# Order and placement of the 31-tap depthwise convolution on the Vector engine: channel blocks taken in pairs, with earlier tap slots

A Trainium2 kernel in raw Bass, reviewed for correctness before it was run.

## The reference

~~~python
import math
import jax, jax.numpy as jnp
from jax import lax
import numpy as np
D_MODEL = 1024
BATCH = 1
SEQ = 512
DEPTH = 1
SG_WIDTH = 512
SG_GROUPS = 8
SG_GROUP_DIM = SG_WIDTH // SG_GROUPS
CHUNK = 128
CV_WIDTH = 512
CV_KERNEL = 31
SB_HEADS = 8
SB_HEAD_DIM = 64
SB_WIDTH = SB_HEADS * SB_HEAD_DIM
Q_BLOCK = 128
N_BRANCH = 3
D_FF = 2816
FFN_KERNEL = 3
IN_COLS = 2 * SG_WIDTH + 2 * CV_WIDTH + 3 * SB_WIDTH + N_BRANCH * D_MODEL
EPS = 1e-6
def rms_norm(x, g):
    xf = x.astype(jnp.float32)
    y = xf * lax.rsqrt(jnp.mean(xf * xf, axis=-1, keepdims=True) + EPS)
    return (y * g.astype(jnp.float32)).astype(x.dtype)
def layer_norm(x, g, b):
    xf = x.astype(jnp.float32)
    mu = jnp.mean(xf, axis=-1, keepdims=True)
    xc = xf - mu
    y = xc * lax.rsqrt(jnp.mean(xc * xc, axis=-1, keepdims=True) + EPS)
    return (y * g.astype(jnp.float32) + b.astype(jnp.float32)).astype(x.dtype)
def causal_depthwise_conv(x, w, b):
    k_width, ch = w.shape
    y = lax.conv_general_dilated(
        x, w[:, None, :].astype(x.dtype), window_strides=(1,), padding=[(k_width - 1, 0)],
        dimension_numbers=("NWC", "WIO", "NWC"), feature_group_count=ch)
    return y + b.astype(x.dtype)
def chunked_spatial_gating(v, w_s, b_s):
    bsz, t, _ = v.shape
    vc = v.reshape(bsz, t // CHUNK, CHUNK, SG_GROUPS, SG_GROUP_DIM)
    tril = jnp.tril(jnp.ones((CHUNK, CHUNK), dtype=bool))
    w_m = jnp.where(tril[None], w_s, jnp.zeros_like(w_s)).astype(v.dtype)
    out = jnp.einsum("gts,bcsgd->bctgd", w_m, vc) + b_s.T.astype(v.dtype)[:, :, None]
    return out.reshape(bsz, t, SG_WIDTH)
def stick_breaking_attention(q, k, v):
    bsz, t, h, dh = q.shape
    q = q.transpose(0, 2, 1, 3)
    k = k.transpose(0, 2, 1, 3)
    v = v.transpose(0, 2, 1, 3)
    scale = 1.0 / math.sqrt(dh)
    outs = []
    for i in range(t // Q_BLOCK):
        ctx = (i + 1) * Q_BLOCK
        q_blk = q[:, :, i * Q_BLOCK:ctx]
        z = jnp.einsum("bhqd,bhkd->bhqk", q_blk, k[:, :, :ctx]).astype(jnp.float32) * scale
        q_pos = i * Q_BLOCK + jnp.arange(Q_BLOCK)
        k_pos = jnp.arange(ctx)
        mask = k_pos[None, :] < q_pos[:, None]
        log_1m_beta = jnp.where(mask, jax.nn.log_sigmoid(-z), 0.0)
        cs = lax.cumsum(log_1m_beta, axis=3)
        log_a = jax.nn.log_sigmoid(z) + (cs[..., -1:] - cs)
        a = jnp.where(mask, jnp.exp(log_a), 0.0)
        outs.append(jnp.einsum("bhqk,bhkd->bhqd", a.astype(v.dtype), v[:, :, :ctx]))
    o = jnp.concatenate(outs, axis=2)
    return o.transpose(0, 2, 1, 3).reshape(bsz, t, h * dh)
def first_inputs(seed: int = 0) -> dict:
    key = jax.random.key(seed)
    ks = jax.random.split(key, 24)
    f32 = jnp.float32
    L, D = DEPTH, D_MODEL
    def nrm(k, shape, scale):
        return jax.random.normal(k, shape, f32) * scale
    return {
        "x": jax.random.normal(ks[0], (BATCH, SEQ, D), f32),
        "ln1_g": 1.0 + nrm(ks[1], (L, D), 0.05),
        "w_in": nrm(ks[2], (L, D, IN_COLS), D ** -0.5),
        "b_gate": nrm(ks[3], (L, N_BRANCH, D), 0.1),
        "sg_ln_g": 1.0 + nrm(ks[4], (L, SG_WIDTH), 0.05),
        "sg_ln_b": nrm(ks[5], (L, SG_WIDTH), 0.05),
        "sg_w": nrm(ks[6], (L, SG_GROUPS, CHUNK, CHUNK), CHUNK ** -0.5),
        "sg_b": 1.0 + nrm(ks[7], (L, SG_GROUPS, CHUNK), 0.1),
        "w_a_out": nrm(ks[8], (L, SG_WIDTH, D), SG_WIDTH ** -0.5),
        "cv_w": nrm(ks[9], (L, CV_KERNEL, CV_WIDTH), CV_KERNEL ** -0.5),
        "cv_b": nrm(ks[10], (L, CV_WIDTH), 0.05),
        "cv_ln_g": 1.0 + nrm(ks[11], (L, CV_WIDTH), 0.05),
        "cv_ln_b": nrm(ks[12], (L, CV_WIDTH), 0.05),
        "w_b_out": nrm(ks[13], (L, CV_WIDTH, D), CV_WIDTH ** -0.5),
        "q_norm_g": 1.0 + nrm(ks[14], (L, SB_HEAD_DIM), 0.05),
        "k_norm_g": 1.0 + nrm(ks[15], (L, SB_HEAD_DIM), 0.05),
        "w_c_out": nrm(ks[16], (L, SB_WIDTH, D), SB_WIDTH ** -0.5),
        "w_out": nrm(ks[17], (L, D, D), D ** -0.5),
        "ln2_g": 1.0 + nrm(ks[18], (L, D), 0.05),
        "w_up": nrm(ks[19], (L, D, 2 * D_FF), D ** -0.5),
        "ffn_conv_w": nrm(ks[20], (L, FFN_KERNEL, 2 * D_FF), FFN_KERNEL ** -0.5),
        "ffn_conv_b": nrm(ks[21], (L, 2 * D_FF), 0.05),
        "w_down": nrm(ks[22], (L, D_FF, D), D_FF ** -0.5),
    }
def first_block(x, ln1_g, w_in, b_gate, sg_ln_g, sg_ln_b, sg_w, sg_b, w_a_out,
              cv_w, cv_b, cv_ln_g, cv_ln_b, w_b_out, q_norm_g, k_norm_g, w_c_out,
              w_out, ln2_g, w_up, ffn_conv_w, ffn_conv_b, w_down):
    bsz, t, d = x.shape
    split_at = np.cumsum([2 * SG_WIDTH, 2 * CV_WIDTH, 3 * SB_WIDTH]).tolist()
    for l in range(DEPTH):
        h = rms_norm(x, ln1_g[l])
        z = h @ w_in[l]
        z_a, z_b, z_c, z_g = jnp.split(z, split_at, axis=-1)
        a = jax.nn.gelu(z_a)
        u, v = jnp.split(a, 2, axis=-1)
        v = layer_norm(v, sg_ln_g[l], sg_ln_b[l])
        y_a = (u * chunked_spatial_gating(v, sg_w[l], sg_b[l])) @ w_a_out[l]
        p, g_lin = jnp.split(z_b, 2, axis=-1)
        c = p * jax.nn.sigmoid(g_lin)
        c = causal_depthwise_conv(c, cv_w[l], cv_b[l])
        c = jax.nn.silu(layer_norm(c, cv_ln_g[l], cv_ln_b[l]))
        y_b = c @ w_b_out[l]
        q, k, vv = jnp.split(z_c, 3, axis=-1)
        q = rms_norm(q.reshape(bsz, t, SB_HEADS, SB_HEAD_DIM), q_norm_g[l])
        k = rms_norm(k.reshape(bsz, t, SB_HEADS, SB_HEAD_DIM), k_norm_g[l])
        vv = vv.reshape(bsz, t, SB_HEADS, SB_HEAD_DIM)
        y_c = stick_breaking_attention(q, k, vv) @ w_c_out[l]
        gates = jax.nn.sigmoid(z_g.reshape(bsz, t, N_BRANCH, d) + b_gate[l].astype(z_g.dtype))
        merged = gates[:, :, 0] * y_a + gates[:, :, 1] * y_b + gates[:, :, 2] * y_c
        x = x + merged @ w_out[l]
        h2 = rms_norm(x, ln2_g[l])
        up = causal_depthwise_conv(h2 @ w_up[l], ffn_conv_w[l], ffn_conv_b[l])
        gate, val = jnp.split(up, 2, axis=-1)
        x = x + (jax.nn.silu(gate) * val) @ w_down[l]
    return x
D_RNN = 1024
N_RNN_BLOCKS = 8
RNN_BLOCK = D_RNN // N_RNN_BLOCKS
CONV_WIDTH = 4
LRU_C = 8.0
HEAD_DIM = 64
N_Q_HEADS = 16
N_KV_HEADS = 4
Q_PER_KV = N_Q_HEADS // N_KV_HEADS
D_ATTN = N_Q_HEADS * HEAD_DIM
D_KV = N_KV_HEADS * HEAD_DIM
WINDOW = 128
BLOCK = 128
ROPE_DIM = HEAD_DIM // 4
ROPE_THETA = 500000.0
NORM_EPS = 1e-6
OFF_RNN_X = 0
OFF_RNN_G = OFF_RNN_X + D_RNN
OFF_Q = OFF_RNN_G + D_RNN
OFF_K = OFF_Q + D_ATTN
OFF_V = OFF_K + D_KV
OFF_ATTN_G = OFF_V + D_KV
OFF_MERGE_R = OFF_ATTN_G + D_ATTN
OFF_MERGE_A = OFF_MERGE_R + D_MODEL
D_IN = OFF_MERGE_A + D_MODEL
def rms_norm_2(x, g):
    xf = x.astype(jnp.float32)
    y = xf * lax.rsqrt(jnp.mean(xf * xf, axis=-1, keepdims=True) + NORM_EPS)
    return (y * g.astype(jnp.float32)).astype(x.dtype)
def causal_depthwise_conv_2(u, w, b):
    C = u.shape[-1]
    y = lax.conv_general_dilated(
        u, w.astype(u.dtype)[:, None, :], window_strides=(1,),
        padding=[(CONV_WIDTH - 1, 0)], dimension_numbers=("NWC", "WIO", "NWC"),
        feature_group_count=C)
    return y + b.astype(u.dtype)
def block_diag_linear(u, w, b):
    B, S, _ = u.shape
    ub = u.reshape(B, S, N_RNN_BLOCKS, RNN_BLOCK)
    y = jnp.einsum("bsnc,ncd->bsnd", ub, w.astype(u.dtype))
    return y.reshape(B, S, D_RNN) + b.astype(u.dtype)
def rg_lru(u, w_a, b_a, w_x, b_x, lam):
    r = jax.nn.sigmoid(block_diag_linear(u, w_a, b_a).astype(jnp.float32))
    i = jax.nn.sigmoid(block_diag_linear(u, w_x, b_x).astype(jnp.float32))
    log_a = -LRU_C * r * jax.nn.softplus(-lam.astype(jnp.float32))
    a = jnp.exp(log_a)
    b = jnp.sqrt(-jnp.expm1(2.0 * log_a)) * (i * u.astype(jnp.float32))
    def combine(c1, c2):
        a1, b1 = c1
        a2, b2 = c2
        return a1 * a2, a2 * b1 + b2
    _, h = lax.associative_scan(combine, (a, b), axis=1)
    return h.astype(u.dtype)
def rope_tables(seq_len):
    pos = jnp.arange(seq_len, dtype=jnp.float32)
    inv_freq = ROPE_THETA ** (-jnp.arange(0, ROPE_DIM, 2, dtype=jnp.float32) / ROPE_DIM)
    ang = pos[:, None] * inv_freq[None, :]
    return jnp.cos(ang)[:, None, :], jnp.sin(ang)[:, None, :]
def apply_partial_rope(t, cos, sin):
    half = ROPE_DIM // 2
    c = cos.astype(t.dtype)
    s = sin.astype(t.dtype)
    t1 = t[..., :half]
    t2 = t[..., half:ROPE_DIM]
    rot = jnp.concatenate([t1 * c - t2 * s, t2 * c + t1 * s], axis=-1)
    return jnp.concatenate([rot, t[..., ROPE_DIM:]], axis=-1)
def sliding_window_attention_with_sinks(q, k, v, sinks):
    B, S, _, _ = q.shape
    nb = S // BLOCK
    qb = q.reshape(B, nb, BLOCK, N_KV_HEADS, Q_PER_KV, HEAD_DIM)
    kb = k.reshape(B, nb, BLOCK, N_KV_HEADS, HEAD_DIM)
    vb = v.reshape(B, nb, BLOCK, N_KV_HEADS, HEAD_DIM)
    zeros = jnp.zeros_like(kb[:, :1])
    kw = jnp.concatenate([jnp.concatenate([zeros, kb[:, :-1]], axis=1), kb], axis=2)
    vw = jnp.concatenate([jnp.concatenate([zeros, vb[:, :-1]], axis=1), vb], axis=2)
    scale = 1.0 / math.sqrt(HEAD_DIM)
    scores = jnp.einsum("bnqkgd,bnjkd->bnkgqj", qb, kw).astype(jnp.float32) * scale
    blk = jnp.arange(nb)[:, None, None]
    q_abs = blk * BLOCK + jnp.arange(BLOCK)[None, :, None]
    k_abs = (blk - 1) * BLOCK + jnp.arange(2 * BLOCK)[None, None, :]
    valid = (k_abs <= q_abs) & (q_abs - k_abs < WINDOW) & (k_abs >= 0)
    scores = jnp.where(valid[None, :, None, None, :, :], scores, -jnp.inf)
    sink = sinks.astype(jnp.float32).reshape(N_KV_HEADS, Q_PER_KV)[None, None, :, :, None]
    m = jnp.maximum(jnp.max(scores, axis=-1), sink)
    p = jnp.exp(scores - m[..., None])
    denom = jnp.sum(p, axis=-1) + jnp.exp(sink - m)
    probs = (p / denom[..., None]).astype(v.dtype)
    out = jnp.einsum("bnkgqj,bnjkd->bnqkgd", probs, vw)
    return out.reshape(B, S, D_ATTN)
def second_inputs(seed: int = 0) -> dict:
    key = jax.random.key(seed)
    ks = jax.random.split(key, 17)
    f32 = jnp.float32
    x = jax.random.normal(ks[0], (BATCH, SEQ, D_MODEL), f32)
    norm_g = 1.0 + 0.02 * jax.random.normal(ks[1], (DEPTH, D_MODEL), f32)
    w_in = jax.random.normal(ks[2], (DEPTH, D_MODEL, D_IN), f32) * D_MODEL ** -0.5
    conv_w = jax.random.normal(ks[3], (DEPTH, CONV_WIDTH, D_RNN), f32) * CONV_WIDTH ** -0.5
    conv_b = 0.02 * jax.random.normal(ks[4], (DEPTH, D_RNN), f32)
    lru_w_a = jax.random.normal(ks[5], (DEPTH, N_RNN_BLOCKS, RNN_BLOCK, RNN_BLOCK), f32) * RNN_BLOCK ** -0.5
    lru_b_a = 0.02 * jax.random.normal(ks[6], (DEPTH, D_RNN), f32)
    lru_w_x = jax.random.normal(ks[7], (DEPTH, N_RNN_BLOCKS, RNN_BLOCK, RNN_BLOCK), f32) * RNN_BLOCK ** -0.5
    lru_b_x = 0.02 * jax.random.normal(ks[8], (DEPTH, D_RNN), f32)
    a0 = jax.random.uniform(ks[9], (DEPTH, D_RNN), f32, 0.9, 0.999)
    lru_lambda = jnp.log(a0) - jnp.log1p(-a0)
    attn_sinks = 0.5 * jax.random.normal(ks[10], (DEPTH, N_Q_HEADS), f32)
    w_rnn_out = jax.random.normal(ks[11], (DEPTH, D_RNN, D_MODEL), f32) * D_RNN ** -0.5
    w_attn_out = jax.random.normal(ks[12], (DEPTH, D_ATTN, D_MODEL), f32) * D_ATTN ** -0.5
    w_o = jax.random.normal(ks[13], (DEPTH, D_MODEL, D_MODEL), f32) * D_MODEL ** -0.5
    final_norm_g = 1.0 + 0.02 * jax.random.normal(ks[14], (D_MODEL,), f32)
    return {"x": x, "norm_g": norm_g, "w_in": w_in, "conv_w": conv_w, "conv_b": conv_b,
            "lru_w_a": lru_w_a, "lru_b_a": lru_b_a, "lru_w_x": lru_w_x, "lru_b_x": lru_b_x,
            "lru_lambda": lru_lambda, "attn_sinks": attn_sinks, "w_rnn_out": w_rnn_out,
            "w_attn_out": w_attn_out, "w_o": w_o, "final_norm_g": final_norm_g}
def second_block(x, norm_g, w_in, conv_w, conv_b, lru_w_a, lru_b_a, lru_w_x, lru_b_x,
              lru_lambda, attn_sinks, w_rnn_out, w_attn_out, w_o, final_norm_g):
    B, S, _ = x.shape
    cos, sin = rope_tables(S)
    for l in range(DEPTH):
        h = rms_norm_2(x, norm_g[l])
        proj = jnp.einsum("bsd,de->bse", h, w_in[l])
        u = proj[..., OFF_RNN_X:OFF_RNN_G]
        g_rnn = proj[..., OFF_RNN_G:OFF_Q]
        q = proj[..., OFF_Q:OFF_K].reshape(B, S, N_Q_HEADS, HEAD_DIM)
        k = proj[..., OFF_K:OFF_V].reshape(B, S, N_KV_HEADS, HEAD_DIM)
        v = proj[..., OFF_V:OFF_ATTN_G].reshape(B, S, N_KV_HEADS, HEAD_DIM)
        g_attn = proj[..., OFF_ATTN_G:OFF_MERGE_R]
        m_rnn = proj[..., OFF_MERGE_R:OFF_MERGE_A]
        m_attn = proj[..., OFF_MERGE_A:D_IN]
        u = causal_depthwise_conv_2(u, conv_w[l], conv_b[l])
        y_rnn = rg_lru(u, lru_w_a[l], lru_b_a[l], lru_w_x[l], lru_b_x[l], lru_lambda[l]) * jax.nn.silu(g_rnn)
        q = apply_partial_rope(q, cos, sin)
        k = apply_partial_rope(k, cos, sin)
        y_attn = sliding_window_attention_with_sinks(q, k, v, attn_sinks[l]) * jax.nn.silu(g_attn)
        merged = (jax.nn.sigmoid(m_rnn) * jnp.einsum("bsr,rd->bsd", y_rnn, w_rnn_out[l])
                  + jax.nn.sigmoid(m_attn) * jnp.einsum("bsa,ad->bsd", y_attn, w_attn_out[l]))
        x = x + jnp.einsum("bsd,de->bse", merged, w_o[l])
    return rms_norm_2(x, final_norm_g)
def setup_inputs(seed=0):
    out = dict(first_inputs(seed))
    for name, value in second_inputs(seed + 1).items():
        if name != "x":
            out[name + "_2"] = value
    return out
def reference(
    x, ln1_g, w_in, b_gate, sg_ln_g, sg_ln_b, sg_w, sg_b, w_a_out, cv_w, cv_b, cv_ln_g, cv_ln_b,
    w_b_out, q_norm_g, k_norm_g, w_c_out, w_out, ln2_g, w_up, ffn_conv_w, ffn_conv_b, w_down,
    norm_g_2, w_in_2, conv_w_2, conv_b_2, lru_w_a_2, lru_b_a_2, lru_w_x_2, lru_b_x_2,
    lru_lambda_2, attn_sinks_2, w_rnn_out_2, w_attn_out_2, w_o_2, final_norm_g_2,
):
    x = first_block(
        x, ln1_g, w_in, b_gate, sg_ln_g, sg_ln_b, sg_w, sg_b, w_a_out, cv_w, cv_b, cv_ln_g,
        cv_ln_b, w_b_out, q_norm_g, k_norm_g, w_c_out, w_out, ln2_g, w_up, ffn_conv_w,
        ffn_conv_b, w_down,
    )
    return second_block(
        x, norm_g_2, w_in_2, conv_w_2, conv_b_2, lru_w_a_2, lru_b_a_2, lru_w_x_2, lru_b_x_2,
        lru_lambda_2, attn_sinks_2, w_rnn_out_2, w_attn_out_2, w_o_2, final_norm_g_2,
    )
_drawn_inputs = setup_inputs
def setup_inputs(seed=0):
    import zlib
    import numpy as np
    out = dict(_drawn_inputs(seed))
    spreads = {}
    factors = {'sg_ln_g': 4.952,
     'sg_ln_b': 4.713,
     'cv_ln_g': 2.93,
     'cv_ln_b': 3.515,
     'q_norm_g': 7.554,
     'k_norm_g': 7.9,
     'norm_g_2': 8.0,
     'conv_b_2': 5.558,
     'lru_b_a_2': 42.343,
     'lru_b_x_2': 35.286,
     'attn_sinks_2': 38.72,
     'final_norm_g_2': 8.086}
    for name, (base, spread) in spreads.items():
        noise = np.random.default_rng([zlib.crc32(name.encode()), seed]).standard_normal(out[name].shape)
        drawn = base * np.exp(spread * noise) if base else spread * noise
        out[name] = __import__('jax').numpy.asarray(drawn.astype(out[name].dtype))
    for name, factor in factors.items():
        out[name] = (out[name] * factor).astype(out[name].dtype)
    return out
~~~

## The kernel before

This version passed the check below.

Parts that the change does not touch are left out, as marked.

~~~python
import math
from contextlib import ExitStack
import concourse.bass as bass
from concourse import mybir
F32 = mybir.dt.float32
F32R = mybir.dt.float32r
ALU = mybir.AluOpType
ACT = mybir.ActivationFunctionType
AX = mybir.AxisListType
P = 128
SEQ = 512
TT = SEQ // P
D = 1024
KD = D // P
W = 512
KW = W // P
CHUNK = 128
CVK = 31
HEADS = 8
DH = 64
D_FF = 2816
NF = D_FF // P
FFK = 3
EPS = 1e-6
BIG = 1e30
RNN_TAPS = 4
KVH = 4
QPK = 4
ROPE_DIM = 16
ROPE_HALF = ROPE_DIM // 2
ROPE_THETA = 500000.0
LRU_C = 8.0
IN_U, IN_VSG, IN_P, IN_G, IN_Q, IN_K, IN_V, IN_GATE = (i * W for i in range(8))
IN2_U, IN2_G, IN2_Q, IN2_KV, IN2_GA, IN2_MR, IN2_MA = 0, 1024, 2048, 3072, 3584, 4608, 5632
U_A = 0
U_B = U_A + 16
U_C = U_B + 12
U_D = U_C + 36
U_E = U_D + 8
U_F = U_E + 2 * NF
U_G = U_F + NF
U_GA = U_G + 12
U_GR = U_GA + 8
U_H = U_GR + 16
U_O = U_H + 32
U_END = U_O + 8
BRANCHES = (0, 2, 1)
DR_A = KD
DR_B = DR_A + 16
DR_C = DR_B + 12
DR_D = DR_C + 48
DR_E = DR_D + KD
DR_F = DR_E + 2 * NF
DR_G = DR_F + KD
DR_GA = DR_G + 12
DR_GR = DR_GA + 8
DR_H = DR_GR + 16
DR_O = DR_H + 32
V_CVW = 0
V_QKG = V_CVW + CVK * KW
V_FW = [128, 128 + NF * 2, 256]
V_CW2 = V_FW[1] + NF * 2
V_LN1 = V_CW2 + RNN_TAPS * KD
V_FB = V_FW[2] + NF * 2
V_BG = V_FB + NF * 2
V_LN2 = V_BG + 3 * KD
V_NG2 = V_LN2 + KD
V_CVB = 384
V_CLG = V_CVB + KW
V_CLB = V_CLG + KW
V_CB2 = V_CLB + KW
V_BA = V_CB2 + KD
V_BX = V_BA + KD
V_LAM = V_BX + KD
V_END = V_LAM + KD
assert V_LN1 + KD == 256 and V_NG2 + KD == 384
S_RTOK = 0
S_SP8 = 4
S_QKS = 16
S_LN = 80
S_ATT = 140
S_FIN = 200
S_NSP8 = 220
N_VEC = 21
# ... lines 85 to 92 left out
def program(nc, x, ln1_g, w_in, b_gate, sg_ln_g, sg_ln_b, sg_w, sg_b, w_a_out, cv_w, cv_b, cv_ln_g,
# ... lines 94 to 102 left out
    with ExitStack() as ctx:
        STAGE = at("STAGE", [P, 2, 2048], F32, 0)
        WH = at("WH", [P, 4, 1024], F32R, 16)
        WL = at("WL", [P, 4, 1024], F32R, 32)
        XH = at("XH", [P, KD, SEQ], F32R, 48)
        XL = at("XL", [P, KD, SEQ], F32R, 64)
        IDENT = at("IDENT", [P, P], F32, 80)
        NTRI = at("NTRI", [P, P], F32, 80.5)
        NONE_ = at("NONES", [P, P], F32, 81)
        ONES = at("ONES", [P, P], F32, 81.5)
        MSTR = at("MSTR", [P, 2, P], F32, 82)
        MMIN = at("MMIN", [P, 2, P], F32, 83)
        VEC = at("VEC", [P, 512], F32, 84)
        RBC = at("RBC", [P, SEQ], F32, 86)
        SGB = at("SGB", [P, KW, P], F32, 88)
        SMALL = at("SMALL", [P, 256], F32, 90)
        SS = at("SS", [P, SEQ], F32, 91)
        SQ = at("SQ", [P, SEQ], F32, 93)
        MINC = at("MINC", [P, P], F32, 95)
        SINK = at("SINK", [P, 16], F32, 95.5)
        ROPE = at("ROPE", [P, TT, 16], F32, 95.5625)
        XTOK = at("XTOK", [P, TT, D], F32, 96)
        QK = at("QK", [P, 2, TT, W], F32, 96)
        MERG = at("MERG", [P, KD, SEQ], F32, 96)
        XCM = at("XCM", [P, KD, SEQ], F32, 112)
        QKT = at("QKT", [P, 2, KW, SEQ], F32, 112)
        VATT = at("VATT", [P, TT, W], F32, 128)
        VSG = at("VSG", [P, TT, W], F32, 136)
        TG1 = at("TG1", [P, SEQ], F32, 144)
        CPAD = at("CPAD", [P, KW, 544], F32, 146)
        CACC = at("CACC", [P, KW, SEQ], F32, 155)
        UU = at("UU", [P, KW, SEQ], F32, 163)
        ATT = at("ATT", [P, KW, SEQ], F32, 171)
        SGLN = at("SGLN", [P, 2, W], F32, 171)
        ABUF = at("ABUF", [P, 1280], F32, 179)
        WT = at("WT", [P, 8, P], F32, 184)
        SGW = at("SGW", [P, 8, P], F32, 188)
        BH = at("BH", [P, KW, SEQ], F32R, 179)
        BL = at("BL", [P, KW, SEQ], F32R, 187)
        ROWS = at("ROWS", [P, 4, P], F32, 195)
        E1 = at("E1", [P, 1280], F32, 195)
        SPB = at("SPB", [P, 1280], F32, 200)
        TG0 = at("TG0", [P, SEQ], F32, 205)
        GS = at("GS", [P, 4, SEQ], F32, 195)
        TMPY = at("TMPY", [P, SEQ], F32, 203)
        X1 = at("X1", [P, KD, SEQ], F32, 112)
        MH = at("MH", [P, KD, SEQ], F32R, 128)
        ML = at("ML", [P, KD, SEQ], F32R, 144)
        GF = at("GF", [P, NF, SEQ], F32, 128)
        FH = at("FH", [P, 2, 2, SEQ], F32R, 172)
        FL = at("FL", [P, 2, 2, SEQ], F32R, 180)
        UPB = at("UPB", [P, 4, 516], F32, 188)
        YB = at("YB", [P, 4, SEQ], F32, 197)
        YA = at("YA", [P, KD, SEQ], F32, 96)
        Q2 = at("Q2", [P, TT, D], F32, 128)
        YR = at("YR", [P, KD, SEQ], F32, 128)
        KDUP = at("KDUP", [P, TT, KVH, 2 * DH], F32, 144)
        LRUW = at("LRUW", [P, 2 * KD, P], F32, 144)
# ... lines 161 to 163 left out
        AM = at("AM", [P, 3, P], F32, 182)
        S2 = [at("S2A", [P, 2, 2, 256], F32, 183.5), None]
        PT = at("PT", [P, 2, 2, 2, P], F32, 187.5)
        UP2 = at("UP2", [P, 2, 516], F32, 191.5)
        RT = at("RT", [P, 4, SEQ], F32, 196)
        S2[1] = at("S2B", [P, 2, 2, 256], F32, 195.625)
        RR = [at(f"RR{i}", [P, SEQ], F32, 199.625 + 2 * i) for i in range(2)]
        II = [at(f"II{i}", [P, SEQ], F32, 203.625 + 2 * i) for i in range(2)]
        UC = [at("UC0", [P, SEQ], F32, 80.5), at("UC1", [P, SEQ], F32, 88)]
        GT = at("GT", [P, 2, SEQ], F32, 91)
# ... lines 174 to 177 left out
        FG = at("FG", [P, D], F32, 148)
# ... lines 179 to 182 left out
        SQF = at("SQF", [P, D], F32, 64)
        PS = ctx.enter_context(nc.psum_tensor("PS", [P, 8, 512], F32))
        XSCR = nc.dram_tensor("x_channel_major", [P, KD * SEQ], F32, kind="Internal").ap()
        def sem(name):
            return ctx.enter_context(nc.semaphore(name))
# ... lines 188 to 212 left out
        min_ready, a_ready, av_done, att_read = (sem("min_ready"), sem("a_ready"), sem("av_done"),
                                                 sem("att_read"))
        tg_act, tg_used = sem("tg_act"), sem("tg_used")
        c_sum, c_mean, c_cent, c_sq, c_ssum, c_var, c_ve, c_sd, c_norm, c_ready = (
            sem("c_sum"), sem("c_mean"), sem("c_cent"), sem("c_sq"), sem("c_ssum"), sem("c_var"),
# ... lines 218 to 231 left out
        s2_mask, qk2_done, s2_max, s2_exp, s2_ready, pt_t, pt_ready, pv_done, pv_read = (
            sem("s2_mask"), sem("qk2_done"), sem("s2_max"), sem("s2_exp"), sem("s2_ready"),
            sem("pt_t"), sem("pt_ready"), sem("pv_done"), sem("pv_read"))
        c_tap, y_tap = sem("c_tap"), sem("y_tap")
        bh2_ready, bl2_ready, gs2_ready, merged2 = (sem("bh2_ready"), sem("bl2_ready"),
                                                    sem("gs2_ready"), sem("merged2"))
# ... lines 238 to 386 left out
        def _(act):
# ... lines 388 to 452 left out
            for n in range(U_A, U_B):
                hi(n + 4)
                if n == 2:
                    roots(0)
                j, t = divmod(n - 4, 4)
                if j in (0, 1):
                    act.wait_ge(drained, DR_A + 4 * j + t + 1)
# ... lines 460 to 473 left out
            for i in range(12):
                hi(U_B + i + 4)
                if i in (0, 1):
                    if i == 0:
                        act.wait_ge(xscr_out, 16)
                        act.wait_ge(vec_ready, 3)
                    for c in range(KW):
                        act.wait_ge(qkt_t, 4 * i + c + 1)
                        act.activation(QKT[:, i, c, :], PS[:, 2 + c, :], ACT.Copy,
# ... lines 483 to 506 left out
            for b in range(3):
                if b == 0:
                    act.wait_ge(tg_used, 8)
                    act.wait_ge(av_done, HEADS)
                    src = UU
# ... lines 512 to 514 left out
                for q in range(2):
                    for r in range(6):
# ... lines 517 to 522 left out
                        if b == 1 and q == 1 and r == 3:
                            for c in range(KW):
                                act.wait_ge(c_cent, c + 1)
                                if c:
# ... lines 527 to 533 left out
                        if b == 2 and q == 0 and r == 0:
                            act.wait_ge(unit_done, U_C + 24)
                            act.wait_ge(c_ve, 1)
                            act.activation(TG0[:], TG0[:], ACT.Sqrt).then_inc(c_sd, 1)
                            for c in range(KW):
                                act.wait_ge(c_norm, c + 1)
                                act.activation(CACC[:, c, :], CACC[:, c, :], ACT.Silu,
                                               scale=col(V_CLG + c), bias=col(V_CLB + c))\
                                   .then_inc(c_ready, 1)
                            act.wait_ge(c_ready, KW)
                            act.activation(BH[:], CACC[:], ACT.Copy).then_inc(bh_ready, 1)
                    if b == 2 and q == 0:
# ... lines 546 to 657 left out
            for s in range(16 + 3):
                m, q = divmod(s, 4)
                if s < 16:
                    hi(U_GR + s + 4)
# ... lines 662 to 702 left out
                    for m in (2 * i - 8, 2 * i - 7):
                        act.wait_ge(merged2, m + 1)
                        act.activation(M2H[:, m, :], MERG2[:, m, :], ACT.Copy).then_inc(m2h_ready, 1)
            for t in range(TT):
                act.wait_ge(x2t_t, t + 1)
                act.activation(XT2[:, t, :], PS[:, 4 + 2 * (t % 2):6 + 2 * (t % 2), :]
                               .rearrange("p b c -> p (b c)"), ACT.Copy).then_inc(x2t_ready, 1)
            for i in range(4):
                hi(U_O + i + 4)
            for t in range(TT):
                act.wait_ge(drained, DR_O + 4 + t + 1)
                if t:
                    act.wait_ge(fin_sq, t)
                act.activation(SQF[:], XT2[:, t, :], ACT.Square,
                               accum_out=SMALL[:, S_FIN + t:S_FIN + t + 1]).then_inc(fin_sq, 1)
            for t in range(TT):
                act.wait_ge(fin_ms, t + 1)
                act.activation(SMALL[:, S_FIN + t:S_FIN + t + 1], SMALL[:, S_FIN + t:S_FIN + t + 1],
                               ACT.Sqrt).then_inc(fin_sd, 1)
        @block.vector
        def _(dve):
            nv = 0
            def link(ins):
                nonlocal nv
                ins.then_inc(vchain, 1)
                nv += 1
                dve.wait_ge(vchain, nv)
            def lo(n, i=0):
                dve.wait_ge(hi_done, n + 1 + 4 * i)
                dve.tensor_tensor(ring(WL, n), staged(n), ring(WH, n).bitcast(F32), ALU.subtract)\
                   .then_inc(lo_done, 1)
            def feed(e, k, src, g):
                dve.wait_ge(xh_ready, KD * e + k + 1)
                dve.scalar_tensor_tensor(XL[:, k, :], src[:, k, :], col(g + k),
                                         XH[:, k, :].bitcast(F32), ALU.mult, ALU.subtract)\
                   .then_inc(xl_ready, 1)
            def norm(e):
                dve.wait_ge(stat_done, e + 1)
                b = 2 if e == 2 else 6
                dve.tensor_scalar(RBC[:], PS[:, b + 1, :], 1.0 / D, EPS, ALU.mult, ALU.add)\
                   .then_inc(ms_ready, 1)
                dve.tensor_scalar(SMALL[:, 0:TT], PS[:, b, 0:TT], 1.0 / D, EPS, ALU.mult, ALU.add)\
                   .then_inc(ms_ready, 1)
                dve.wait_ge(rt_ready, 2 * e + 2)
                dve.reciprocal(SMALL[:, 0:TT], SMALL[:, 0:TT]).then_inc(r_ready, 1)
                dve.reciprocal(RBC[:], RBC[:]).then_inc(r_ready, 1)
            def rtok(t):
                return SMALL[:, t:t + 1]
            dve.memset(ROWS[:], 0.0).then_inc(vec_ready, 1)
            dve.wait_ge(vec_t, 1)
            dve.tensor_copy(VEC[:], PS[:, 0, :]).then_inc(vec_ready, 1)
            dve.wait_ge(vec_ready, 2)
            dve.tensor_scalar(col(V_QKG), col(V_QKG), DH ** -0.5, None, ALU.mult)\
               .then_inc(vec_ready, 1)
            for k in range(KD):
                dve.wait_ge(xt_done, k + 1)
                dve.tensor_copy(XCM[:, k, :], PS[:, k, :]).then_inc(drained, 1)
                dve.wait_ge(drained, k + 1)
                feed(0, k, XCM, V_LN1)
                if k in (1, 3):
                    lo(k - 1)
                    lo(k)
            ssq = SMALL[:, S_QKS:S_QKS + 64]
            for n in range(U_A, U_B + 4):
                j, t = divmod(n - 4, 4)
                if n < U_B:
                    lo(n + 4)
                if n == 2:
                    norm(0)
                    dve.wait_ge(r_ready, 2)
                if n >= 4:
                    if t == 0:
                        dve.wait_ge(unit_done, U_A + 4 * j + 4)
                    dst = (QK[:, 0, t, :], QK[:, 1, t, :], VSG[:, t, :], VATT[:, t, :])[j]
                    dve.tensor_scalar(dst, PS[:, 4 * (j % 2) + t, :], rtok(t), None, ALU.mult)\
                       .then_inc(drained, 1)
                if 0 <= j < 2:
                    dve.wait_ge(qk_sq, 4 * j + t + 1)
                    dve.tensor_reduce(SMALL[:, S_QKS + 8 * (4 * j + t):S_QKS + 8 * (4 * j + t) + 8],
                                      TG1[:].rearrange("p (h d) -> p h d", d=DH), AX.X, ALU.add)\
                       .then_inc(qk_red, 1)
                if n == U_B - 5:
                    dve.wait_ge(qk_red, 8)
                    dve.tensor_scalar(ssq, ssq, 1.0 / DH, EPS, ALU.mult, ALU.add).then_inc(qk_ms, 1)
                if n == U_B - 3:
                    dve.wait_ge(qk_rt, 1)
                    link(dve.reciprocal(ssq, ssq))
                    for i in range(2):
                        for tt in range(TT):
                            c = S_QKS + 8 * (4 * i + tt)
                            v = QK[:, i, tt, :].rearrange("p (h d) -> p h d", d=DH)
                            dve.tensor_tensor(v, v, SMALL[:, c:c + 8].unsqueeze(2)
                                              .broadcast_to([P, HEADS, DH]), ALU.mult)\
                               .then_inc(qk_ready, 1)
                if n == U_B:
                    dve.wait_ge(bc_in, 16 * 12)
                    for tt in range(TT):
                        dve.wait_ge(vg_ready, tt + 1)
                        dve.bn_stats(SMALL[:, S_LN + 6 * tt:S_LN + 6 * tt + 6], VSG[:, tt, :])\
                           .then_inc(vchain, 1)
                        nv += 1
                    dve.wait_ge(vchain, nv)
                    for tt in range(TT):
                        dve.bn_aggr(SMALL[:, S_LN + 24 + 2 * tt:S_LN + 26 + 2 * tt],
                                    SMALL[:, S_LN + 6 * tt:S_LN + 6 * tt + 6]).then_inc(vchain, 1)
                        nv += 1
                    dve.wait_ge(vchain, nv)
                    var = SMALL[:, S_LN + 24:S_LN + 32].rearrange("p (t two) -> p t two", two=2)[:, :, 1]
                    dve.tensor_scalar(SMALL[:, S_LN + 40:S_LN + 44], var, EPS, None, ALU.add)\
                       .then_inc(vg_var, 1)
            dve.wait_ge(vg_sd, 1)
            sd = SMALL[:, S_LN + 40:S_LN + 44]
            link(dve.reciprocal(sd, sd))
            for tt in range(TT):
                link(dve.tensor_scalar(VSG[:, tt, :], VSG[:, tt, :],
                                       SMALL[:, S_LN + 24 + 2 * tt:S_LN + 25 + 2 * tt],
                                       SMALL[:, S_LN + 40 + tt:S_LN + 41 + tt],
                                       ALU.subtract, ALU.mult))
                link(dve.tensor_tensor(VSG[:, tt, :], VSG[:, tt, :], SGLN[:, 0, :], ALU.mult))
                dve.tensor_tensor(VSG[:, tt, :], VSG[:, tt, :], SGLN[:, 1, :], ALU.add)\
                   .then_inc(vn_ready, 1)
            taps_done = 0
            def taps(k):
                nonlocal taps_done
                for _ in range(k):
                    if taps_done == CVK * KW:
                        return
                    j, c = divmod(taps_done, KW)
                    if j == 0:
                        ins = dve.tensor_scalar(CACC[:, c, :], CPAD[:, c, 2:2 + SEQ], col(V_CVW + c),
                                                col(V_CVB + c), ALU.mult, ALU.add)
                    else:
                        dve.wait_ge(c_tap, taps_done - KW + 1)
                        ins = dve.scalar_tensor_tensor(
                            CACC[:, c, :], CPAD[:, c, 2 + j:2 + j + SEQ], col(V_CVW + KW * j + c),
                            CACC[:, c, :], ALU.mult, ALU.add)
                    ins.then_inc(c_tap, 1)
                    taps_done += 1
            tg_jobs = {2: CPAD[:, 0, 32:], 3: CPAD[:, 1, 32:], 6: CPAD[:, 2, 32:],
                       7: CPAD[:, 3, 32:], 8: UU[:, 0, :], 9: UU[:, 1, :], 10: UU[:, 2, :],
                       11: UU[:, 3, :]}
            tg_order = sorted(tg_jobs)
            def tg_mult(i):
                if i in tg_jobs:
                    k = tg_order.index(i)
                    dve.wait_ge(tg_act, k + 1)
                    dve.tensor_tensor(tg_jobs[i], tg_jobs[i], (TG0, TG1)[i % 2][:], ALU.mult)\
                       .then_inc(tg_used, 1)
            for i in range(12):
                dve.wait_ge(unit_done, U_B + i + 1)
                if i in (0, 1, 4, 5):
                    c = i % 4 + (2 if i >= 4 else 0)
                    dst = CPAD[:, c, 32:]
                else:
                    dst = (TG0, TG1)[i % 2][:]
                    if i >= 6:
                        dve.wait_ge(tg_used, tg_order.index(i) - 1)
                dve.tensor_tensor(dst, PS[:, i % 2, :], RBC[:], ALU.mult).then_inc(drained, 1)
                tg_mult(i - 1)
                h = i - 4
                if 0 <= h < HEADS:
                    rows_ = slice(DH * (h % 2), DH * (h % 2) + DH)
                    dve.wait_ge(av_done, h + 1)
                    dve.tensor_copy(ATT[rows_, h // 2, :], PS[rows_, 2 + 3 * (h % 2), :])\
                       .then_inc(att_read, 1)
                h = i - 3
                if 0 <= h < HEADS:
                    b0 = 2 + 3 * (h % 2)
                    dve.wait_ge(tri_done, h + 1)
                    z = PS[:, b0:b0 + 2, 0:P]
                    dve.tensor_tensor(z, z, MMIN[:], ALU.min).then_inc(min_ready, 1)
                    z = PS[:, b0:b0 + 3, :].rearrange("p b c -> p (b c)")[:, 896:1152]
                    dve.tensor_tensor(z, z, MMIN[:].rearrange("p a c -> p (a c)"), ALU.min)\
                       .then_inc(min_ready, 1)
                if i == 0:
                    for q in range(2):
                        dve.wait_ge(wt_t, q + 1)
                        dve.tensor_tensor(WT[:, 4 * q:4 * q + 4, :],
                                          PS[:, 6 + q, :].rearrange("p (g t) -> p g t", t=P),
                                          MINC[:].unsqueeze(1).broadcast_to([P, 4, P]), ALU.mult)\
                           .then_inc(wt_ready, 1)
                lo(U_B + i + 4)
                if i in (1, 2):
                    for c in (2 * i - 2, 2 * i - 1):
                        dve.wait_ge(sg_done, c + 1)
                        dve.tensor_tensor(UU[:, c, :].rearrange("p (n t) -> p n t", t=P),
                                          PS[:, 6 + c % 2, :].rearrange("p (n t) -> p n t", t=P),
                                          SGB[:, c, :].unsqueeze(1).broadcast_to([P, TT, P]), ALU.add)\
                           .then_inc(sg_read, 1)
                h = i - 2
                if 0 <= h < HEADS:
                    b0 = 2 + 3 * (h % 2)
                    dve.wait_ge(ln_ready, h + 1)
                    if h:
                        dve.wait_ge(tri_done, h)
                    dve.scalar_tensor_tensor(
                        SPB[:], PS[:, b0:b0 + 3, :].rearrange("p b c -> p (b c)")[:, 0:1280], 0.0, E1[:],
                        ALU.max, ALU.add).then_inc(sp_ready, 1)
                    dve.wait_ge(sp_ready, 3 * h + 1)
                    z = SPB[:, 0:1024].rearrange("p (a c) -> p a c", a=2)[:, :, 0:P]
                    dve.tensor_tensor(z, z, MSTR[:], ALU.mult).then_inc(sp_ready, 1)
                    z = SPB[:, 896:1152]
                    dve.tensor_tensor(z, z, MSTR[:].rearrange("p a c -> p (a c)"), ALU.mult)\
                       .then_inc(sp_ready, 1)
                if i >= 9:
                    taps(8)
            tg_mult(11)
            for b in range(3):
                for q in range(2):
                    for r in range(6):
                        n = U_C + 12 * b + 6 * q + r
                        dve.wait_ge(unit_done, n + 1)
                        if r < 4:
                            dve.tensor_tensor(GS[:, r, :], PS[:, r, :], RBC[:], ALU.mult)\
                               .then_inc(drained, 1)
                        lo(n + 4)
                        if r == 5:
                            for m in range(4):
                                mm = 4 * q + m
                                dve.wait_ge(gs_ready, 8 * b + 4 * q + m + 1)
                                dst = MERG[:, mm, :] if b == 0 else TMPY[:]
                                if b == 2 and mm:
                                    dve.wait_ge(merged, mm)
                                dve.tensor_tensor(dst, PS[:, 4 + m, :], GS[:, m, :], ALU.mult)\
                                   .then_inc(drained, 1)
                                if b:
                                    dve.wait_ge(drained, DR_C + 16 * b + 8 * q + 4 + m + 1)
                                    ins = dve.tensor_tensor(MERG[:, mm, :], MERG[:, mm, :], TMPY[:],
                                                            ALU.add)
                                    if b == 2:
                                        ins.then_inc(merged, 1)
                                    else:
                                        link(ins)
                        if b < 2 and q == 0 and r == 0:
                            src = (UU, ATT)[b]
                            dve.wait_ge(bh_ready, b + 1)
                            dve.tensor_tensor(BL[:], src[:], BH[:].bitcast(F32), ALU.subtract)\
                               .then_inc(bl_ready, 1)
                        taps(7 if r == 4 else 5)
                        if b == 1 and q == 1 and r == 1:
                            assert taps_done == CVK * KW
                            dve.wait_ge(c_tap, CVK * KW)
                            link(dve.tensor_tensor(TG1[:], CACC[:, 0, :], CACC[:, 1, :], ALU.add))
                            link(dve.tensor_tensor(TG0[:], CACC[:, 2, :], CACC[:, 3, :], ALU.add))
                            dve.tensor_tensor(TG1[:], TG1[:], TG0[:], ALU.add).then_inc(c_sum, 1)
                        if b == 1 and q == 1 and r == 2:
                            dve.wait_ge(c_mean, 1)
                            for c in range(KW):
                                dve.scalar_tensor_tensor(CACC[:, c, :], PS[:, 4, :], -1.0 / W,
                                                         CACC[:, c, :], ALU.mult, ALU.add)\
                                   .then_inc(c_cent, 1)
                        if b == 1 and q == 1 and r == 3:
                            for c in range(KW):
                                dve.wait_ge(c_sq, c + 1)
                                if c:
                                    dve.wait_ge(c_ssum, c)
                                    ins = dve.tensor_tensor(TG0[:], TG0[:], TG1[:], ALU.add)
                                else:
                                    ins = dve.tensor_copy(TG0[:], TG1[:])
                                ins.then_inc(c_ssum, 1)
                        if b == 2 and q == 0 and r == 0:
                            dve.wait_ge(c_var, 1)
                            dve.tensor_scalar(TG0[:], PS[:, 5, :], 1.0 / W, EPS, ALU.mult, ALU.add)\
                               .then_inc(c_ve, 1)
                            dve.wait_ge(c_sd, 1)
                            link(dve.reciprocal(TG0[:], TG0[:]))
                            for c in range(KW):
                                dve.tensor_tensor(CACC[:, c, :], CACC[:, c, :], TG0[:], ALU.mult)\
                                   .then_inc(c_norm, 1)
                            dve.wait_ge(bh_ready, 3)
                            dve.tensor_tensor(BL[:], CACC[:], BH[:].bitcast(F32), ALU.subtract)\
                               .then_inc(bl_ready, 1)
                    if b == 2:
                        for m in range(4 * q, 4 * q + 4):
                            dve.wait_ge(mh_ready, m + 1)
                            dve.tensor_tensor(ML[:, m, :], MERG[:, m, :], MH[:, m, :].bitcast(F32),
                                              ALU.subtract).then_inc(ml_ready, 1)
            dve.wait_ge(xres_in, 16)
            for m in range(KD):
                dve.wait_ge(unit_done, U_D + m + 1)
                dve.tensor_tensor(X1[:, m, :], PS[:, m % 4, :], X1[:, m, :], ALU.add)\
                   .then_inc(drained, 1)
                dve.wait_ge(drained, DR_D + m + 1)
                feed(1, m, X1, V_LN2)
                lo(U_D + m + 4)
            norm(1)
            dve.wait_ge(r_ready, 4)
            dve.wait_ge(consts, 9)
            def up_conv(r, f0, i):
                c = r % 2 + (NF if r >= 2 else 0) + 2 * f0 + 2 * i
                dve.wait_ge(y_first, 4 * f0 + r + 1 + 4 * i)
                dve.scalar_tensor_tensor(YB[:, r, :], UPB[:, r, 3:515], VEC[:, bass.ds(V_FW[1] + c, 1)],
                                         YB[:, r, :], ALU.mult, ALU.add).then_inc(y_tap, 1)
                dve.wait_ge(y_tap, 4 * f0 + r + 1 + 4 * i)
                dve.scalar_tensor_tensor(YB[:, r, :], UPB[:, r, 2:514], VEC[:, bass.ds(V_FW[0] + c, 1)],
                                         YB[:, r, :], ALU.mult, ALU.add).then_inc(y_conv, 1)
            def up_body(i, f0, last):
                for r in range(4):
                    dve.wait_ge(unit_done, U_E + 4 * f0 + r + 1 + 4 * i)
                    dve.tensor_tensor(UPB[:, r, 4:516], PS[:, r, :], RBC[:], ALU.mult)\
                       .then_inc(drained, 1)
                    if r:
                        up_conv(r - 1, f0, i)
                    if last:
                        lo(U_E + 4 * f0 + r + 4)
                    else:
                        lo(U_E + 4 * f0 + 4 + r, i)
                up_conv(3, f0, i)
                for r in range(2):
                    dve.wait_ge(y_silu, 2 * f0 + r + 1 + 2 * i)
                    if r == 0:
                        dve.wait_ge(y_conv, 4 * f0 + 4 + 4 * i)
                    dve.tensor_tensor(GF[:, bass.ds(2 * f0 + r + 2 * i, 1), :],
                                      YB[:, r:r + 1, :], YB[:, r + 2:r + 3, :], ALU.mult)\
                       .then_inc(gf_ready, 1)
            up_body(0, 0, False)
            with dve.Fori(0, NF // 2 - 2) as i:
                up_body(i, 1, False)
            def ff_lo(kk):
                dve.wait_ge(fh_ready, kk + 1)
                dve.tensor_tensor(FL[:, kk % 2], GF[:, 2 * kk:2 * kk + 2, :], FH[:, kk % 2].bitcast(F32),
                                  ALU.subtract).then_inc(fl_ready, 1)
            ff_lo(0)
            up_body(0, NF // 2 - 1, True)
            for kk in range(NF // 2):
                if kk < NF // 2 - 1:
                    ff_lo(kk + 1)
                lo(U_F + 2 * kk + 4)
                lo(U_F + 2 * kk + 5)
            for m in range(KD):
                if m % 4 == 0:
                    dve.wait_ge(unit_done, U_G - 1 + m // 4)
                dve.tensor_tensor(X1[:, m, :], PS[:, (m + 4) % 8, :], X1[:, m, :], ALU.add)\
                   .then_inc(drained, 1)
                dve.wait_ge(drained, DR_F + m + 1)
                feed(2, m, X1, V_NG2)
            for j in range(3):
                for t in range(TT):
                    if j == 0:
                        lo(U_G + t + 4)
                    if j == 0 and t == 2:
                        norm(2)
                        dve.wait_ge(r_ready, 6)
                for t in range(TT):
                    if t == 0:
                        dve.wait_ge(unit_done, U_G + 4 * j + 4)
                    if j < 2:
                        dve.tensor_scalar(Q2[:, t, 512 * j:512 * j + 512], PS[:, 4 - 4 * j + t, :], rtok(t),
                                          DH ** -0.5, ALU.mult, ALU.mult).then_inc(drained, 1)
                    else:
                        dve.tensor_scalar(KDUP[:, t, :, 0:DH],
                                          PS[:, 4 + t, 0:256].rearrange("p (g d) -> p g d", d=DH),
                                          rtok(t), None, ALU.mult)
                        dve.tensor_scalar(V2[:, t, :], PS[:, 4 + t, 256:512], rtok(t), None, ALU.mult)\
                           .then_inc(drained, 1)
                    if j == 0:
                        lo(U_G + t + 8)
                    if j == 1:
                        lo(U_G + t + 12)
            dve.wait_ge(drained, DR_G + 12)
            for v, nh in ((Q2[:].rearrange("p t (h d) -> p t h d", d=DH), 16),
                          (KDUP[:], KVH)):
                a, b2 = v[:, :, :, 0:8], v[:, :, :, 8:16]
                cos = ROPE[:, :, 0:8].unsqueeze(2).broadcast_to([P, TT, nh, 8])
                sin = ROPE[:, :, 8:16].unsqueeze(2).broadcast_to([P, TT, nh, 8])
                r_ = [RT[:, z, 0:TT * nh * 8].rearrange("p (t h d) -> p t h d", t=TT, h=nh)
# ... lines 1069 to 1083 left out
            def window_read(s):
                g, nb = divmod(s, TT)
                dve.wait_ge(pv_done, s + 1)
                ya = YA[:, 2 * g:2 * g + 2, nb * P:(nb + 1) * P]
# ... lines 1088 to 1091 left out
            def window_max(s):
                g, nb = divmod(s, TT)
                buf = S2[s % 2]
                dve.wait_ge(qk2_done, s + 1)
# ... lines 1096 to 1141 left out
            for s in range(19):
                m, q = divmod(s, 4)
                if s < 16:
                    dve.wait_ge(unit_done, U_GR + s + 1)
# ... lines 1146 to 1226 left out
        def _(pe):
# ... lines 1228 to 1309 left out
            for i in range(12):
# ... lines 1311 to 1314 left out
                if i < 2:
                    pe.wait_ge(qk_ready, 4 * i + 4)
                    for c in range(KW):
                        if i:
                            pe.wait_ge(qkt_ready, c + 1)
# ... lines 1320 to 1372 left out
            def branch(b, i, ln):
                n0 = U_C + 12 * b
                for q in range(2):
                    for r in range(4):
# ... lines 1377 to 1385 left out
                        if ln == 1 and q == 1 and r == 3:
                            pe.wait_ge(c_cent, KW)
                        if ln == 2 and q == 0 and r == 0:
                            pe.wait_ge(c_ssum, KW)
                            pe.wait_ge(drained, DR_C + 32)
                            mm(PS[:, 5, :], ONES[:], TG0[:], True, True).then_inc(c_var, 1)
# ... lines 1392 to 1397 left out
                    for u in range(2):
                        quad_unit(n0 + 6 * q + 4 + u, u, 4, BH, BL, KW, 12 * i)
            pe.wait_ge(att_read, HEADS)
            branch(0, 0, 0)
# ... lines 1402 to 1477 left out
            for s in range(19):
# ... lines 1479 to 1481 left out
                if s >= 3:
                    g, nb = divmod(s - 3, TT)
                    pe.wait_ge(pt_ready, s - 2)
                    if s >= 4:
# ... lines 1486 to 1508 left out
                if s < 16:
                    g, nb = divmod(s, TT)
                    if s == 0:
                        pe.wait_ge(q2t_ready, KD + KVH)
# ... lines 1513 to 1563 left out
INPUTS = ["x", "ln1_g", "w_in", "b_gate", "sg_ln_g", "sg_ln_b", "sg_w", "sg_b", "w_a_out", "cv_w",
# ... lines 1565 to 1575 left out
def kernel(**inputs):
# ... lines 1577 to 1582 left out
    args = [nc.dram_tensor(name, a.shape, mybir.dt.from_np(a.dtype), kind="ExternalInput").ap()
            for name, a in arrays.items()]
    out = nc.dram_tensor("out", inputs["x"].shape, F32, kind="ExternalOutput").ap()
# ... lines 1586 to 1589 left out
~~~

## The change

The convolution taps for the second branch used to walk all four channel blocks at each tap, so they could start only once all four gated `CPAD` blocks existed. The new order finishes blocks 0 and 1 before blocks 2 and 3, so the first pair can start at `i == 4` of the attention loop, as soon as its two gate products are done. Six taps go into each of the eight remaining loop trips, and fewer go into the branch loop. This fills idle Vector time beside attention and relieves the branch section, with each channel's arithmetic unchanged.

~~~diff
--- before.py
+++ after.py
@@ -826,14 +826,17 @@
                 nonlocal taps_done
                 for _ in range(k):
                     if taps_done == CVK * KW:
                         return
-                    j, c = divmod(taps_done, KW)
+                    pair, rest = divmod(taps_done, 2 * CVK)
+                    j, c = rest // 2, 2 * pair + rest % 2
+                    if rest == 0:
+                        dve.wait_ge(tg_used, 2 * pair + 2)
                     if j == 0:
                         ins = dve.tensor_scalar(CACC[:, c, :], CPAD[:, c, 2:2 + SEQ], col(V_CVW + c),
                                                 col(V_CVB + c), ALU.mult, ALU.add)
                     else:
-                        dve.wait_ge(c_tap, taps_done - KW + 1)
+                        dve.wait_ge(c_tap, taps_done - 1)
                         ins = dve.scalar_tensor_tensor(
                             CACC[:, c, :], CPAD[:, c, 2 + j:2 + j + SEQ], col(V_CVW + KW * j + c),
                             CACC[:, c, :], ALU.mult, ALU.add)
                     ins.then_inc(c_tap, 1)
@@ -903,10 +906,10 @@
                     dve.tensor_tensor(z, z, MSTR[:], ALU.mult).then_inc(sp_ready, 1)
                     z = SPB[:, 896:1152]
                     dve.tensor_tensor(z, z, MSTR[:].rearrange("p a c -> p (a c)"), ALU.mult)\
                        .then_inc(sp_ready, 1)
-                if i >= 9:
-                    taps(8)
+                if i >= 4:
+                    taps(6)
             tg_mult(11)
             for b in range(3):
                 for q in range(2):
                     for r in range(6):
@@ -937,9 +940,9 @@
                             src = (UU, ATT)[b]
                             dve.wait_ge(bh_ready, b + 1)
                             dve.tensor_tensor(BL[:], src[:], BH[:].bitcast(F32), ALU.subtract)\
                                .then_inc(bl_ready, 1)
-                        taps(7 if r == 4 else 5)
+                        taps((4, 4, 4, 4, 7, 0)[r])
                         if b == 1 and q == 1 and r == 1:
                             assert taps_done == CVK * KW
                             dve.wait_ge(c_tap, CVK * KW)
                             link(dve.tensor_tensor(TG1[:], CACC[:, 0, :], CACC[:, 1, :], ALU.add))
~~~

## The check

The check is the build for the chip, then a run in the instruction-level simulator with its race detector on. The run must end, and the outputs must be finite and agree with the reference within bounds. The ways it can end:

A. it passes
B. a data race: two accesses to the same memory (SBUF, PSUM or DRAM) that nothing orders, a PSUM bank conflict among them
C. a semaphore race: a wait that different increments can meet, or an increment or clear that is not ordered with a wait and can change what the wait sees
D. deadlock or hang: instructions wait on each other for ever, whether the build finds the cycle, the simulator stops, or the run times out
E. NaN or inf turns up in an output or on the way
F. wrong values: finite, but they differ from the reference by more than the check allows
G. a read of memory that was never written or still holds another tile's data, or an access out of bounds
H. the build refuses the kernel: no space, an operand or instruction that the hardware rules do not allow, or a check of the builder such as low-precision accumulation
I. the chip stops the program with an error

## The review, before the run

**Index map.** `divmod(taps_done, 2 * CVK)` gives `pair` 0 for counts 0–61 and 1 for 62–123. `j = rest // 2` runs 0..30 twice per pair, and `c = 2 * pair + rest % 2` gives blocks 0,1 then 2,3. Every (j, c) occurs once. Each block still sees j in ascending order and starts with the `tensor_scalar` that sets `CACC`, bias included, so the sums keep their rounding. The weight column `V_CVW + KW * j + c` still matches the old layout. The last slice ends at 2+30+512 = 544, the width of `CPAD`.

**Accumulator chain.** The Trainium skill's VectorE page says the pipeline drain does not make a same-engine read-after-write safe, so the semaphore matters. Tap n reads what tap n−2 wrote. Tap n−2 brings `c_tap` to n−1, and the code waits for `taps_done - 1`. At n=2 the wait is 1. At n=64, the first accumulation of pair 1, it is 63, which tap 62 supplies. The first two taps of pair 1 read no accumulator. All visible increments come from the in-order Vector queue.

**Gate products.** The old start at `i >= 9` leaned on `dve.wait_ge(tg_used, tg_order.index(i) - 1)`, which is 4 at i=9. The new start loses that cover and replaces it with `dve.wait_ge(tg_used, 2 * pair + 2)`.
- `tg_order` is 2,3,6,7,8,…, so the first two increments are `CPAD` blocks 0 and 1, and the next two are blocks 2 and 3.
- At i=4, `tg_mult(i - 1)` is `tg_mult(3)`. It is issued before `taps(6)` in the same trip, so the value 2 is reachable.
- Pair 1 waits for 4, which `tg_mult(7)` gives at i=8.
- Neither wait can block on a later Vector instruction, and `tg_mult(3)` already waited for ACT there. No new cross-engine cycle appears.

**Overlap with block 2 and 3 writes.** Trips i=4 and 5 drain into `CPAD[:, 2]` and `CPAD[:, 3]`. By the end of the attention loop only 8×6 = 48 taps have run, all in pair 0. Count 62 is crossed in b=0, q=0, r=3 (48+12=60, then 64), after `tg_mult(11)`.

**Budget against the assertion.** One q pass gives 4+4+4+4+7+0 = 23. After b=0 the count is 48+46 = 94, and after b=1, q=0 it is 117. At b=1, q=1, r=0 it is 121. At r=1 the call comes before `assert taps_done == CVK * KW` and stops at 124 by the early return. The margin is one tap. The build passes, and the following `c_tap` wait of 124 is met.

**Storage.** `CACC` holds KiB 155–163. Its visible first-block neighbours are `CPAD` (146–154.5) and `UU` (163–171). `ML` (144–160) and `GF` (128–172) alias it but are written later, at places that did not move. The taps touch no PSUM, so bank order and `drained` counts are unchanged. `TG0` and `TG1` are reused for the mean at the same point as before, after all gate products.

**Least trusted place.** The zeros in columns 2..31 of `CPAD` come from code not shown, and the first Vector wait on `consts` is far later. Taps now read the pad at i=4 rather than i=9. However, `MINC` at i=0, `MSTR` at i=2 and `MMIN` at i=3 have no visible direct Vector wait on `consts` either. They must be ordered through PE or ACT before then, and the pad most likely belongs to that same early set. No visible pre-branch step between i=4 and i=9 looks like the place where a constant first becomes ordered. `VEC` was copied and used by Vector long before.

A: 91%, B: 3%, C: 1%, D: 1%, E: 0.5%, F: 1%, G: 1.5%, H: 0.5%, I: 0.5%

Forecast: A

## The result

The version failed with a data race.

~~~text
RaceCondition: Single-core race (core 0)
WRITE(GS_91) without proper synchronization with prior op READ(GS_91) which is DVE instruction #268, but this WRITE is only synchronized with DVE instructions through #264.
Prior Instruction I-2571 : DVE TensorTensor wait:S[gs_ready]>=1 out=[dt.float32@MERG_71_set:[[4096, 128], [1, 512]]] in=[dt.float32@PS_set+2048:[[4096, 128], [1, 512]], dt.float32@GS_91_set:[[2048, 128], [1, 512]]] op=AluOpType.mult  update:S[drained]++1
Current Instruction I-2579 : DVE TensorTensor wait:S[unit_done]>=35 out=[dt.float32@GS_91_set:[[2048, 128], [1, 512]]] in=[dt.float32@PS_set:[[4096, 128], [1, 512]], dt.float32@RBC_61_set:[[512, 128], [1, 512]]] op=AluOpType.mult  update:S[drained]++1
~~~

## The repair

A later version passed the same check. Against the failing version:

~~~diff
--- before.py
+++ after.py
@@ -902,26 +902,28 @@
                         SPB[:], PS[:, b0:b0 + 3, :].rearrange("p b c -> p (b c)")[:, 0:1280], 0.0, E1[:],
                         ALU.max, ALU.add).then_inc(sp_ready, 1)
                     dve.wait_ge(sp_ready, 3 * h + 1)
                     z = SPB[:, 0:1024].rearrange("p (a c) -> p a c", a=2)[:, :, 0:P]
                     dve.tensor_tensor(z, z, MSTR[:], ALU.mult).then_inc(sp_ready, 1)
                     z = SPB[:, 896:1152]
                     dve.tensor_tensor(z, z, MSTR[:].rearrange("p a c -> p (a c)"), ALU.mult)\
                        .then_inc(sp_ready, 1)
                 if i >= 4:
-                    taps(6)
+                    taps(5 if i < 11 else 2)
             tg_mult(11)
             for b in range(3):
                 for q in range(2):
                     for r in range(6):
                         n = U_C + 12 * b + 6 * q + r
                         dve.wait_ge(unit_done, n + 1)
                         if r < 4:
+                            if b or q:
+                                dve.wait_ge(drained, DR_C + 16 * b + 8 * q - 4 + r + 1)
                             dve.tensor_tensor(GS[:, r, :], PS[:, r, :], RBC[:], ALU.mult)\
                                .then_inc(drained, 1)
                         lo(n + 4)
                         if r == 5:
                             for m in range(4):
                                 mm = 4 * q + m
                                 dve.wait_ge(gs_ready, 8 * b + 4 * q + m + 1)
                                 dst = MERG[:, mm, :] if b == 0 else TMPY[:]
                                 if b == 2 and mm:
@@ -935,19 +937,19 @@
                                     if b == 2:
                                         ins.then_inc(merged, 1)
                                     else:
                                         link(ins)
                         if b < 2 and q == 0 and r == 0:
                             src = (UU, ATT)[b]
                             dve.wait_ge(bh_ready, b + 1)
                             dve.tensor_tensor(BL[:], src[:], BH[:].bitcast(F32), ALU.subtract)\
                                .then_inc(bl_ready, 1)
-                        taps((4, 4, 4, 4, 7, 0)[r])
+                        taps((5, 5, 5, 5, 8, 0)[r])
                         if b == 1 and q == 1 and r == 1:
                             assert taps_done == CVK * KW
                             dve.wait_ge(c_tap, CVK * KW)
                             link(dve.tensor_tensor(TG1[:], CACC[:, 0, :], CACC[:, 1, :], ALU.add))
                             link(dve.tensor_tensor(TG0[:], CACC[:, 2, :], CACC[:, 3, :], ALU.add))
                             dve.tensor_tensor(TG1[:], TG1[:], TG0[:], ALU.add).then_inc(c_sum, 1)
                         if b == 1 and q == 1 and r == 2:
                             dve.wait_ge(c_mean, 1)
                             for c in range(KW):
~~~

## Which parts matter

Each of these was run through the same check:

- only the part of the repair at lines 911 to 911 (from `taps(6)`) of the failing version: was refused by the build ("AssertionError:  /   line 1589, in kernel: program(nc, *args, out) /   line 722, in program: @block.vector")
- only the part of the repair at lines 919 to 919 (from `dve.tensor_tensor(GS[:, r, :], PS[:, r, :], RBC[:], ALU.mult)\`) of the failing version: passed the check
- only the part of the repair at lines 944 to 944 (from `taps((4, 4, 4, 4, 7, 0)[r])`) of the failing version: failed with a data race, as before

## Why

**The place.** The tool names two Vector instructions. The wait `gs_ready>=1` is `8 * b + 4 * q + m + 1` with b=0, q=0, m=0. This is the first gate product at r == 5, which reads `GS[:, 0, :]` together with PSUM bank 4. The wait `unit_done>=35` is `n + 1` with n=34. `U_C` is 16+12 = 28, so n = 28+6, which is b=0, q=1, r=0. That instruction drains bank 0 into `GS[:, 0, :]`. The buffer is overwritten with no wait on Vector showing that its last read has finished.

**What ordered it before.** Nothing was written for this purpose. The old `taps(7 if r == 4 else 5)` put five taps after the four products of r == 5. Each tap waited for the tap four places earlier. In b=0, q=0 the count there is 24+27 = 51, so the taps are 51 to 55. Tap 55 waits for `c_tap` 55−4+1 = 52, which means tap 51 is complete. Tap 51 stands behind the four products in the in-order queue, so this wait also covered their reads. The write of the next q pass came after it.

**What the change removed.** The tuple `(4, 4, 4, 4, 7, 0)[r]` issues no tap at r == 5. With b=0 the branch `if b:` is skipped as well, so its `drained` wait and `link(ins)` are absent. The last visible self-wait before the products is that of the seventh tap at r=4, tap 70 (48+16 = 64, so taps 64 to 70). It waits for `taps_done - 1`, which proves tap 68 complete.

Counting back from the read, #268: #267 is `lo(n + 4)`, #266 is tap 70, #265 is tap 69 and #264 is tap 68. This agrees with "only synchronized with DVE instructions through #264". The match rests on counting visible lines, and the PE and ACT waits partly lie in lines left out.

**How far it reaches.** After the write at r=0, the four taps that follow contain self-waits covering the products, so rows r=1 to 3 look protected. For b ≥ 1 each product is followed by a wait on `drained`, which covers the read. The entry to b=1, q=0, r=0 looks exposed in the same way as the reported write. The run stopped before it, so this is not shown.

**The repair.** The line that cures it is `dve.wait_ge(drained, DR_C + 16 * b + 8 * q - 4 + r + 1)` under `if b or q`. Each q pass adds eight to `drained`, four drains and then four products. For b=0, q=1 the wait is `DR_C + 4 + r + 1`, exactly the increment of product m=r of the previous pass. For b=1, q=0 it is `DR_C + 12 + r + 1`, the product of b=0, q=1. This is a real order between read and write, tied to the instruction that reads. That part alone passed the check.

The other two parts rebalance the taps and do not supply the missing order. `(5, 5, 5, 5, 8, 0)` alone still raced, because r == 5 still issues no tap. `taps(5 if i < 11 else 2)` alone was refused by the build with an `AssertionError`. The count explains this: 37+46+23+4+4 = 114 at the assertion, where 124 is required. The two together give 37+56+28 = 121, and the next call of five reaches 124.

## On a chip

Harm on a chip is not shown and looks unlikely here: three other products stand between the read and the overwrite in a queue that the Trainium skill's page "TensorE: Matmul & The Clock Gate" calls strict FIFO. The stale data that "VectorE: DVE Perf Modes" reports concerns a read after a write, and a single intervening op removed it. Neither page measures a write by one instruction of this engine after a read by an earlier one, so safety without the wait is not established either.

## The review in hindsight

On storage the review wrote "The taps touch no PSUM, so bank order and `drained` counts are unchanged." It asked which memory the taps themselves touch. It did not ask which other buffers had been ordered by the taps' `c_tap` waits. `GS` does not appear in the review at all.

The tuple entry 0 at r == 5 was read only as a budget figure, in "One q pass gives 4+4+4+4+7+0 = 23". Taking that trip through the code would have shown four products reading `GS[:, m, :]`, no tap and no `drained` wait for b=0, and then a write to `GS[:, 0, :]` behind a wait on `unit_done` alone.

The review had the right idea elsewhere. On the gate products it wrote "The new start loses that cover", and it cited the same-engine hazard for the accumulator. It did not apply either to the waits removed at r == 5. Its least trusted place, the zeros in `CPAD`, drew no complaint in any run. The index map, the accumulator chain and the assertion count of 124 were right. Case B was given 3%.

## What to carry to other kernels

When work is moved along one engine's stream, list the semaphore waits that leave with it and find every buffer reuse they happened to order, including buffers that the moved work never touches. Follow the trip in which the moved work now issues nothing, and look for a self-wait, between the last read of each reused buffer and its next write, whose count covers that read. Give such a reuse its own wait on the increment of the instruction that reads: in the runs above that wait alone passed, while neither part of the tap redistribution passed alone.
